# A change to a kernel

A Trainium2 kernel in raw Bass. Each change is traced through the code before it is run; then its result is given, and at the end why.

## The inputs

From the reference program:

~~~python
D_MODEL = 1024
BATCH = 1
SEQ = 256
DEPTH = 2
N_MEM = 256
D_MIX = D_MODEL
D_CONV = D_MIX // 4
D_ATTN = D_MIX // 2
D_SSM = D_MIX // 4
ATTN_HEAD_DIM = 64
ATTN_HEADS = D_ATTN // ATTN_HEAD_DIM
SB_BLOCK = 128
CONV_WIDTH = 31
SSM_GROUP = 16
SSM_GROUPS = D_SSM // SSM_GROUP
SSM_STATE = 64
MEM_HEADS = 4
MEM_HEAD_DIM = D_MODEL // MEM_HEADS
PEER_HEADS = 8
PEER_KEYS = 128
PEER_EXPERTS = PEER_KEYS * PEER_KEYS
PEER_QDIM = 256
PEER_HALF = PEER_QDIM // 2
PEER_TOPK = 16
PEER_CHUNK = 128
D_IN = 2 * D_CONV + 3 * D_ATTN + D_SSM
EPS = 1e-6
kernel_name = 'hybrid_conv_sba_s5_peer_block'
_drawn_inputs = setup_inputs
def setup_inputs(seed: int = 0) -> dict:
    key = jax.random.key(seed)
    ks = iter(jax.random.split(key, 48))
    f32 = jnp.float32
    def nrm(shape, scale):
        return jax.random.normal(next(ks), shape, f32) * scale
    def gain(shape):
        return 1.0 + nrm(shape, 0.02)
    L = DEPTH
    G, P, H = SSM_GROUPS, SSM_STATE, SSM_GROUP
    return {
        'x': nrm((BATCH, SEQ, D_MODEL), 1.0),
        'mem': nrm((BATCH, N_MEM, D_MODEL), 1.0),
        'norm_mix_g': gain((L, D_MODEL)),
        'w_in': nrm((L, D_MODEL, D_IN), D_MODEL ** -0.5),
        'conv_w': nrm((L, CONV_WIDTH, D_CONV), CONV_WIDTH ** -0.5),
        'conv_b': nrm((L, D_CONV), 0.02),
        'conv_ln_g': gain((L, D_CONV)),
        'conv_ln_b': nrm((L, D_CONV), 0.02),
        'ssm_lambda_re': -0.5 + nrm((L, G, P), 0.01),
        'ssm_lambda_im': math.pi * jnp.arange(P, dtype=f32) + nrm((L, G, P), 0.01),
        'ssm_log_dt': jax.random.uniform(next(ks), (L, G), f32, math.log(1e-3), math.log(1e-1)),
        'ssm_b_re': nrm((L, G, P, H), (2.0 * H) ** -0.5),
        'ssm_b_im': nrm((L, G, P, H), (2.0 * H) ** -0.5),
        'ssm_c_re': nrm((L, G, H, P), (2.0 * P) ** -0.5),
        'ssm_c_im': nrm((L, G, H, P), (2.0 * P) ** -0.5),
        'ssm_d': nrm((L, D_SSM), 1.0),
        'ssm_glu_w': nrm((L, D_SSM, D_SSM), D_SSM ** -0.5),
        'ssm_glu_b': nrm((L, D_SSM), 0.02),
        'grp_norm_g': gain((L, D_MIX)),
        'w_out': nrm((L, D_MIX, D_MODEL), D_MIX ** -0.5),
        'norm_mem_g': gain((L, D_MODEL)),
        'mem_norm_g': gain((L, D_MODEL)),
        'w_mq': nrm((L, D_MODEL, D_MODEL), D_MODEL ** -0.5),
        'w_mkv': nrm((L, D_MODEL, 2 * D_MODEL), D_MODEL ** -0.5),
        'w_mo': nrm((L, D_MODEL, D_MODEL), D_MODEL ** -0.5),
        'norm_ffn_g': gain((L, D_MODEL)),
        'peer_wq': nrm((L, D_MODEL, PEER_HEADS * PEER_QDIM), D_MODEL ** -0.5),
        'peer_sub_keys': nrm((L, PEER_HEADS, 2, PEER_KEYS, PEER_HALF), PEER_HALF ** -0.5),
        'peer_u': nrm((L, PEER_EXPERTS, D_MODEL), D_MODEL ** -0.5),
        'peer_v': nrm((L, PEER_EXPERTS, D_MODEL), 0.5),
        'final_norm_g': gain((D_MODEL,)),
    }
def setup_inputs(seed=0):
    import zlib
    import numpy as np
    out = dict(_drawn_inputs(seed))
    spreads = {}
    factors = {'ssm_lambda_re': 7.879,
     'ssm_glu_b': 3.126,
     'norm_mem_g': 3.785,
     'mem_norm_g': 3.515,
     'final_norm_g': 2.763}
    for name, (base, spread) in spreads.items():
        noise = np.random.default_rng([zlib.crc32(name.encode()), seed]).standard_normal(out[name].shape)
        drawn = base * np.exp(spread * noise) if base else spread * noise
        out[name] = __import__('jax').numpy.asarray(drawn.astype(out[name].dtype))
    for name, factor in factors.items():
        out[name] = (out[name] * factor).astype(out[name].dtype)
    return out
~~~

## The kernel

This version passes the check below. Parts that the changes do not touch are left out, as marked.

~~~python
import math
import concourse.bass as bass
from concourse import mybir
from contextlib import ExitStack
F32 = mybir.dt.float32
BF16 = mybir.dt.bfloat16
U32 = mybir.dt.uint32
I32 = mybir.dt.int32
ALU = mybir.AluOpType
ACT = mybir.ActivationFunctionType
AXX = mybir.AxisListType.X
P = 128
S = 256
NC = S // P
D = 1024
KT = D // P
L = 2
M = 256
EPS = 1e-6
CH = 256
CT = CH // P
TAPS = 31
HALO = TAPS - 1
AH, AD = 8, 64
G, GH, GP = 16, 16, 64
ST = G * GP // P
MH, MD = 4, 256
PH, NK, TOP = 8, 128, 16
EXPERTS = NK * NK
BIG = 1e30
GONE = -3e38
MAGIC = 1.5 * 2 ** 23
TURN = 6.2831845
PI2 = (6.28125, 0.0019350051879882812, 3.019916050561733e-07)
BW = 256
LIN = (["u", "val", "gate"] + ["q"] * 2 + ["k"] * 2 + ["v"] * 2 + ["mk"] * 4 + ["mv"] * 4
       + ["out"] * 4 + ["mq"] * 4 + ["mo"] * 4 + ["wq"] * 8)
NLIN = len(LIN)
NBLK = NLIN + 1
FIRST = {s: LIN.index(s) for s in LIN}
PRM, _at = {}, 0
for _n, _w in (("conv_w", CT * TAPS), ("conv_b", 2), ("ln_g", 2), ("ln_b", 2), ("ssm_d", 2), ("glu_b", 2),
               ("grp_g", KT), ("mix_g", KT), ("mem_g", KT), ("memn_g", KT), ("ffn_g", KT), ("lam_re", ST), ("lam_im", ST),
               ("log_dt", ST), ("b", 512), ("c", 512), ("glu_w", 512)):
    PRM[_n] = (_at, _at + _w)
    _at += _w
NPRM = _at
NVEC = PRM["b"][0]
RING = 3
EARLY = 32
WIDE = 10
AHEAD = 1
STAY = 2
POCKET = WIDE + STAY + 2
SLOTS = 9
DIAGS = 4
WARM = 3
TP = P + 1
PER = PH * TOP
NST = L * NC
NG = NST * PER
G0 = 100
BEGIN = [0] + [G0 + PER * i + 4 for i in range(NST - 1)]
LAST = G0 + NG + 8
NEVER = 10 ** 9
LATER = [0] + [5] * (NST - 1)
def att_tick(ci, g, step):
    return BEGIN[ci] + 31 + 4 * g + step if ci else (30, 31, 32, 32, 33, 34, 35, 36)[step] + 3 * g
KEYS_AT = [[15, 15] + [13 + i * 27 // 18 for i in range(2, 14)] + [32, 32, 34, 35, 37, 38] + [40 + i for i in range(8)]
           + [53 + i for i in range(4)],
           [113 + i * 3 // 4 for i in range(32)]]
MIX_AT = [6 + i if i < 6 else 12 + (i - 6) * 3 // 2 for i in range(18)]
MQ_AT = [59 + i * 3 // 2 for i in range(8)]
SSM_LATER = [6, 0, 0, 0]
HEADS = [[0, 1, 2, 3], [5, 0, 7, 6, 1, 4, 2, 3], [0, 1, 2, 3, 4], [7, 0, 1, 2, 6, 5, 3, 4]]
KEPT = [[3, 4], [3, 4]]
POCKETS = [[6, 5], [6, 5]]
WQ_AT = [[89, 91, 93, 95], [94 + i * 5 // 2 for i in range(8)],
         [94 + 4 * i for i in range(5)], [94, 98] + [106 + 8 * i for i in range(6)]]
def late_heads(ci):
    if ci % NC == 0:
        return []
    return [(h, TOP * h - 25) for h in range(PH) if h not in HEADS[ci - 1]]
def turned_anew(ci, h):
    return h == late_heads(ci)[0][0] or (ci, h) == (1, PH - 1)
TAKER = ["vector" if (n < 16 or 104 <= n < 144) and n % 8 in (2, 4, 7)
         or n < NG - PER and 44 <= n % PER < 60 and n % 4 == 2 else "tensor" for n in range(NG)]
TAKEN = [TAKER[:n].count(TAKER[n]) for n in range(NG)]
FINAL = [G0 + PER * (NST - 1) + 14, G0 + PER * NST + 3]
SINGLE = NG - 4
HELD = {2: 8, 3: 7}
SLOT = [n % 7 for n in range(20)] + [(6, 8, 0, 1, 7, 2, 3, 4, 5)[n % 9] for n in range(NG - 20)]
USED = [SLOT[:n].count(SLOT[n]) for n in range(NG)]
def in_slot_before(n):
    return max(k for k in range(n) if SLOT[k] == SLOT[n])
def back(ap):
    (pstep, pn), (step, n) = ap.ap
    return bass.AP(ap.tensor, ap.offset + step * (n - 1), [[pstep, pn], [-step, n]])
def begun(pieces):
    return [[next(p, NEVER), p] for p in pieces]
def go_on(strands, tick):
    for s in strands:
        while s[0] <= tick:
            s[0] = next(s[1], NEVER)
def build(nc, x_d, mem_d, blocks_d, prm_d, rows_d, experts0_d, experts1_d, out_d):
    ctx = ExitStack()
    with ctx:
        def sb(name, shape, dt=F32):
            return ctx.enter_context(nc.sbuf_tensor(name, shape, dt))
        def sem(name):
            return ctx.enter_context(nc.semaphore(name))
        x = sb("x", [P, NC, D])
        slots = sb("slots", [P, SLOTS, 2 * D])
        ring = sb("ring", [P, RING, KT * BW])
        kept = sb("kept", [P, STAY, KT * BW])
        prm = sb("prm", [P, NPRM])
        keys = sb("keys", [P, 2 * PH, NK])
        scores = sb("scores", [P, PH, 2 * NK])
        htok = sb("htok", [P, 2, D])
        T = sb("phasor", [P, ST, 2, TP])
        cneg = sb("cneg", [P, ST, 32])
        kv = sb("kv", [P, KT * BW])
        kT = kv[:, 0:4 * S].rearrange("p (t s) -> p t s", t=4)
        vt = kv[:, 4 * S:].rearrange("p (c n) -> p c n", c=NC)
        memK = sb("memK", [P, KT, M])
        memV = sb("memV", [P, 2, D])
        hT = sb("hT", [P, KT, P])
        W_ = sb("w", [P, 2 * ST * TP])
        pr_ = sb("products", [P, 2048])
        uT = sb("uT", [P, CT, P])
        va = sb("va", [P, CT, P])
        sg = sb("sg", [P, CT, P])
        pad = sb("pad", [P, CT, HALO + P])
        qT = sb("qT", [P, 4, P])
        ident = sb("ident", [P, P])
        mask = sb("mask", [P, P], BF16)
        ident16 = sb("ident16", [P, P], BF16)
        onec = sb("onec", [P, 1])
        zero = sb("zero", [P, 1])
        epsb = sb("epsb", [P, 1])
# ... lines 141 to 191 left out
        W = W_[:, 0:2 * ST * P].rearrange("p (t r s) -> p t r s", t=ST, r=2)
# ... lines 193 to 221 left out
        bank = [ctx.enter_context(nc.psum_tensor(f"bank{i}", [P, 512], F32)) for i in range(8)]
        def prm_of(name):
            a, b = PRM[name]
            return prm[:, a:b]
        def gain(name, i):
            a = PRM[name][0] + i
            return prm[:, a:a + 1]
        Bl = prm_of("b").rearrange("p (a r n) -> p a r n", a=2, r=2)
        Cl = prm_of("c").rearrange("p (t r n) -> p t r n", t=ST, r=2)
        gluw = prm_of("glu_w").rearrange("p (k n) -> p k n", k=CT)
        const_ok = sem("const_ok")
        x_in = [sem(f"x_in{c}") for c in range(NC)]
        mem_in = sem("mem_in")
        prm_in = sem("prm_in")
        mats_in = sem("mats_in")
        keys_in = sem("keys_in")
        rows_in = sem("rows_in")
        loaded = [sem(f"loaded{s}") for s in range(POCKET + 2)]
        arrived = [sem(f"arrived{s}") for s in range(SLOTS)]
        pair_used = sem("pair_used")
        filled = [sem(f"filled{b}") for b in range(8)]
        emptied = [sem(f"emptied{b}") for b in range(8)]
        act_step = sem("act_step")
        warm_ready = sem("warm_ready")
        norm_root = sem("norm_root")
        norm_rs = sem("norm_rs")
        norm_diag = sem("norm_diag")
# ... lines 249 to 260 left out
        conv_root = sem("conv_root")
        turned = sem("turned")
        h_left = sem("h_left")
        h_right = sem("h_right")
# ... lines 265 to 270 left out
        ssm_squared = sem("ssm_squared")
# ... lines 272 to 300 left out
        order, spots, free_at = [], [], {}
        second = []
        stays = {}
        def place(ci, what):
            l, c = divmod(ci, NC)
            h = what - FIRST["wq"]
            if c == 0 and h in KEPT[l]:
                return WIDE + KEPT[l].index(h)
            if c == 0 and h in POCKETS[l]:
                return POCKET + POCKETS[l].index(h)
            if ci == 1 and what < 2:
                return WIDE + STAY + what
            if ci == 1 and what in HELD:
                return place_of_slot(HELD[what])
            r = sum(p < WIDE for p, _ in spots) - sum(l == 0 and c and n in HELD for (l, n), c in zip(order, second))
            if EARLY - 2 * RING <= r < EARLY:
                r += RING if r < EARLY - RING else -RING
            return (r + AHEAD) % WIDE if r < EARLY else (r - EARLY) % RING
        def lain(j):
            p, n = spots[j]
            return spots.index((p, n - 1)) if n else None
        def slot_at(p):
            return 2 + (p - RING + 4) % (WIDE - RING)
        def place_of_slot(s):
            return next(p for p in range(RING, WIDE) if slot_at(p) == s)
        def home(p):
            if p < RING:
                return ring[:, p, :]
            if p < WIDE:
                return slots[:, slot_at(p), :]
            if p < WIDE + STAY:
                return kept[:, p - WIDE, :]
            if p < POCKET:
                return (W_, pr_)[p - WIDE - STAY][:, 0:KT * BW]
            if p == POCKET:
                return kv[:, :]
            return T[:, :, :, :].rearrange("p t r s -> p (t r s)")[:, 0:KT * BW]
        lateT = W_[:, 1024:2048].rearrange("p (t s) -> p t s", t=KT)
        def late_home(ci, h):
            return hT if (ci, h) == (1, PH - 1) else lateT
        block = ctx.enter_context(nc.Block())
        @block.tensor
        def _(eng):
            mm = nc.tensor.matmul
            contents = [0] * 8
            pairs_used = [0]
            def fill(b, name):
                if contents[b]:
                    eng.wait_ge(emptied[b], contents[b])
                turn[name] = (b, contents[b])
                contents[b] += 1
            def read_out(name):
                b, n = turn[name]
                eng.wait_ge(emptied[b], n + 1)
            def take(ci, what, whole=True):
# ... lines 356 to 359 left out
                p = place(ci, what)
                j = len(order)
                spots.append((p, sum(p == q for q, _ in spots)))
                order.append((l, what))
                second.append(c)
                if c == 0 and what >= FIRST["wq"] and (what - FIRST["wq"] in KEPT[l]
                                                       or what - FIRST["wq"] not in HEADS[ci]):
                    stays[l, what] = j
                if whole:
                    eng.wait_ge(loaded[p], 16 * (spots[j][1] + 1))
                return home(p), j
            def free_with(j, b):
                free_at[j] = (filled[b], contents[b])
            def free_alone(j, last):
                last.then_inc(pair_used, 1)
                pairs_used[0] += 1
                free_at[j] = (pair_used, pairs_used[0])
            def half(b, w, src, a, rest=None):
                for k in range(KT):
                    if k == KT // 2 and rest:
                        read_out(rest)
                        if rest == ("mix norm", 1, 0):
                            eng.wait_ge(loaded[spots[0][0]], 16)
                    last = mm(bank[b][:, a * P:(a + 1) * P], w[:, k, a * P:(a + 1) * P], src[:, k, :],
                              start=k == 0, stop=k == KT - 1)
                return last
            def norm_turn(ci, name, src):
                for i in range(2):
                    if i and (name, ci) == ("mix norm", 0):
                        eng.wait_ge(x_right, 1)
                    fill(5 + i, (name, i, ci))
                    for a in range(4):
                        last = nc.tensor.transpose(bank[5 + i][:, a * P:(a + 1) * P],
                                                   src[:, (4 * i + a) * P:(4 * i + a + 1) * P], ident[:, :])
                    last.then_inc(filled[5 + i], 1)
            def warm():
                eng.wait_ge(warm_ready, 1)
                for _ in range(WARM):
                    mm(bank[0][:, :], cands[:, 0:P], cands[:, :], start=True, stop=True)
                for _ in range(2):
                    mm(bank[0][:, 0:P], cands[:, 0:P], cands[:, 0:P], start=True, stop=True)
            def mix_lins(ci):
# ... lines 402 to 410 left out
                for n in range(9):
# ... lines 412 to 428 left out
                    else:
# ... lines 430 to 440 left out
                        else:
                            free_with(j, 3)
                            last.then_inc(filled[3], 1)
            def ssm(ci):
                l, c = divmod(ci, NC)
                at = BEGIN[ci] + SSM_LATER[ci]
                by, bg = (2, 5) if ci == 0 else (7, 2)
                for j in (0, 2):
                    yield at + 9 + 4 * j
                    if j == 0:
                        read_out(("lin", 0, ci))
                        eng.wait_ge(mats_in, 16 * (l + 1))
                    for e in range(2):
                        fill(5 + e, ("drive", j + e, ci))
# ... lines 455 to 462 left out
                for pair in ((0, 1), (2,), (3,)) if ci else ((0, 1), (2, 3)):
                    j = pair[-1]
                    yield at + 27 + 2 * j
                    if pair[0] == 0:
                        fill(by, ("ssm y", ci))
                        eng.wait_ge(cbar_ready, 3 * (l + 1))
                    eng.wait_ge(turned, 2 * (4 * ci + j + 1))
                    for a in range(2):
                        for n in range(4 if ci else 2):
# ... lines 472 to 552 left out
            def group_sums(ci):
# ... lines 554 to 556 left out
                eng.wait_ge(attn_squared, 2 * (ci + 1))
                eng.wait_ge(ssm_squared, CT * (ci + 1))
                for i in range(4):
                    mm(bank[4][:, 0:1], sq[:, 2 + i, :], onec[:, :], start=i == 0, stop=i == 3)
# ... lines 561 to 568 left out
                last.then_inc(filled[7], 1)
            def two_rows(ci, n, src, first, b, start, stop):
                w, j = take(ci, n)
                w = w.rearrange("p (k n) -> p k n", k=2)
# ... lines 573 to 584 left out
            def out_lins(ci):
# ... lines 586 to 588 left out
                for i, (b, first, start, stop, ticks) in enumerate(((2, 2, True, False, (41 + late, 43 + late)),
# ... lines 590 to 598 left out
                    if i == 2:
                        eng.wait_ge(ssm_squared, CT * (ci + 1))
                    if i == 3:
                        eng.wait_ge(conv_squared, CT * (ci + 1))
# ... lines 603 to 662 left out
            def mo_lins(ci):
                l = ci // NC
                at = BEGIN[ci] + LATER[ci]
                for i in range(4):
                    yield at + (73, 76, 79, 82)[i]
                    if i == 0:
                        for d in range(2):
                            fill(2 + d, ("mo", d, ci))
                    if i % 2 == 0:
                        read_out(("mem o", i // 2, ci))
                    for _ in two_rows(ci, FIRST["mo"] + i, moT, 2 * i, 2, i == 0, i == 3):
                        yield at + (74, 77, 80, 83)[i]
            def gain_rows(layer, name, banks=(5, 6)):
                eng.wait_ge(rows_in, 16 * (layer + 1))
                for i in range(2):
                    b = banks[i]
                    fill(b, ("gain", i, name))
                    for a in range(4):
                        k = 4 * i + a
                        last = mm(bank[b][:, a * P:(a + 1) * P], ident[0:KT, k:k + 1].to_broadcast([KT, P]),
                                  gains[:, :], start=True, stop=True)
                    last.then_inc(filled[b], 1)
            def final_gains(c):
                yield FINAL[c] - (3, 19)[c]
                gain_rows(L, ("final", c))
# ... lines 688 to 715 left out
            def half_scores(i):
                name = (("keys a", 0, 0), ("keys b", 0, 0))[i]
                fill(5 + i, name)
                mm(bank[5 + i][:, i * NK:(i + 1) * NK], pqT[:, 0, i, :], keys[:, i, :], start=True, stop=True)\
                    .then_inc(filled[5 + i], 1)
# ... lines 721 to 738 left out
                def scores_of(k):
                    g = heads[k]
                    if k == 0:
                        eng.wait_ge(keys_in, 16 * (l + 1))
                    read_out(("wq", g, ci))
                    b = 5 + k % 2 if ci else (5, 6, 5, 6, 4, 7)[k - 1]
                    fill(b, ("keys", g, ci))
                    for i in range(2):
                        last = mm(bank[b][:, i * NK:(i + 1) * NK], pqT[:, k % 2, i, :], keys[:, 2 * g + i, :],
                                  start=True, stop=True)
                    last.then_inc(filled[b], 1)
# ... lines 750 to 889 left out
            for ci in range(NST):
                strands += [mix_lins(ci), ssm(ci), conv(ci), attention(ci), out_lins(ci), group_sums(ci),
                            mem_part(ci), mem_attention(ci), mo_lins(ci), late_queries(ci), queries(ci)]
            strands = begun(strands + [mem_keys(l) for l in range(L)] + [final_gains(c) for c in range(NC)])
            for tick in range(LAST):
                go_on(strands, tick)
                n = tick - G0 - 2
                if 0 <= n < NG and TAKER[n] == "tensor":
                    add_expert(n)
        @block.sync
        def _(eng):
            def full(name):
                b, n = turn[name]
                eng.wait_ge(filled[b], n + 1)
            def read_out(name):
                b, n = turn[name]
                eng.wait_ge(emptied[b], n + 1)
            nc.sync.dma_start(x[:, 0, :], x_d[0:P, :]).then_inc(x_in[0], 16)
            stage = 0
            issue = [j for j in range(len(order)) if spots[j][0] < POCKET]
            for j in range(len(order)):
                if spots[j][0] >= POCKET:
                    l, p = order[j][0], spots[j][0]
                    first = FIRST["mq"] if p == POCKET else FIRST["out"] + 3
                    behind = max(k for k in range(j) if order[k] == (l, first))
                    issue.insert(issue.index(behind), j)
            for j in [j for j in issue if order[j][0] == 0 and second[j] and order[j][1] in HELD]:
                issue.remove(j)
                issue.insert(next(i for i, k in enumerate(issue) if second[k]), j)
            for j in [j for j in issue if order[j][0] == 0 and WIDE <= spots[j][0] < WIDE + STAY]:
                issue.remove(j)
                issue.insert(next(i for i, k in enumerate(issue) if second[k]), j)
            behind = next(j for j in issue if spots[j][0] == WIDE + STAY + 1)
            at = issue.index(behind)
            issue[at:at + RING] = issue[at + 1:at + RING] + [behind]
            for j in issue:
                l, n = order[j]
                what = LIN[n]
                if what == "u" and j:
                    stage += 1
                    if stage == 2:
                        full(("gain", 1, 1))
                        nc.sync.dma_start(gains[:, :], rows_d[1, :, :]).then_inc(rows_in, 16)
                        full(("keys", HEADS[1][-1], 1))
                        nc.sync.dma_start(keys[:, :, :].rearrange("p t n -> p (t n)"),
                                          blocks_d[NBLK + NLIN, :, :]).then_inc(keys_in, 16)
                if j == 2:
                    nc.sync.dma_start(memX[0][:, :, :], mem_d.rearrange("(m p) d -> p m d", p=P))\
                        .then_inc(mem_in, 16)
                if j == 3:
                    nc.sync.dma_start(gains[:, :], rows_d[0, :, :]).then_inc(rows_in, 16)
                    nc.sync.dma_start(prm[:, NVEC:], prm_d[0, :, NVEC:]).then_inc(mats_in, 16)
                if j == 5:
                    nc.sync.dma_start(x[:, 1, :], x_d[P:S, :]).then_inc(x_in[1], 16)
                if n == FIRST["mo"] and stage == 0:
                    nc.sync.dma_start(keys[:, :, :].rearrange("p t n -> p (t n)"), blocks_d[NLIN, :, :])\
                        .then_inc(keys_in, 16)
                if n == FIRST["mq"] + 2 and stage == 1:
                    read_out(("mem norm", 1, 1))
                    nc.sync.dma_start(prm[:, 0:NVEC], prm_d[1, :, 0:NVEC]).then_inc(prm_in, 16)
                    nc.sync.dma_start(prm[:, NVEC:], prm_d[1, :, NVEC:]).then_inc(mats_in, 16)
                if n == FIRST["wq"] + 2 and stage == 1:
                    full(("mo", 1, 1))
                    nc.sync.dma_start(memX[1][:, :, :], mem_d.rearrange("(m p) d -> p m d", p=P))\
                        .then_inc(mem_in, 16)
                p, _ = spots[j]
                if lain(j) is not None:
                    done, count = free_at[lain(j)]
                    eng.wait_ge(done, count)
                if p == WIDE + STAY:
                    full(("mem t", 1, 0))
                if p == WIDE + STAY + 1:
                    full(("mo", 1, 0))
                if p == POCKET:
                    full(("att o", 1, NC * l + 1))
                if p == POCKET + 1:
                    full(("ssm y", NC * l + 1))
                if j == 0:
                    left = KT * BW // 2
                    nc.sync.dma_start(home(p)[:, 0:left], blocks_d[n, :, 0:left]).then_inc(u_left, 16)
                    nc.sync.dma_start(prm[:, 0:NVEC], prm_d[0, :, 0:NVEC]).then_inc(prm_in, 16)
                    nc.sync.dma_start(home(p)[:, left:], blocks_d[n, :, left:]).then_inc(loaded[p], 16)
                    continue
                nc.sync.dma_start(home(p), blocks_d[l * NBLK + n, :, :]).then_inc(loaded[p], 16)
            full(("gain", 1, NST - 1))
            eng.wait_ge(dot_ready, NG - PER + 4)
            nc.sync.dma_start(gains[:, :], rows_d[L, :, :]).then_inc(rows_in, 16)
            for c in range(NC):
                for i, ready in enumerate((out_left, out_right)):
# ... lines 979 to 981 left out
                    if (c, i) == (0, 0):
                        eng.wait_ge(dot_ready, NG)
                    nc.sync.dma_start(out_d[c * P:(c + 1) * P, i * 512:(i + 1) * 512],
                                      outs[c][:, i * 512:(i + 1) * 512]).then_inc(stored, 16)
            eng.wait_ge(stored, 16 * 2 * NC)
# ... lines 987 to 1024 left out
        def _(eng):
            act = nc.scalar.activation
            own = [0]
            def step(ins):
                own[0] += 1
                ins.then_inc(act_step, 1)
                eng.wait_ge(act_step, own[0])
            def full(name):
                b, n = turn[name]
                eng.wait_ge(filled[b], n + 1)
                return bank[b]
            def done(ins, name):
                ins.then_inc(emptied[turn[name][0]], 1)
            def root_ahead():
                act(ahead[:, :], epsb[:, :], ACT.Sqrt)
            def root_of_x(ci, aside=False):
                c = ci % NC
                step(act(squares1 if aside else squares, x[:, c, :], ACT.Square, accum_out=ss[:, :]))
                act(root[:, :], ss[:, :], ACT.Sqrt, scale=1.0 / D, bias=epsb[:, :]).then_inc(norm_root, 1)
            def with_gains(ci, name, g, i):
                src = full((name, i, ci))
                for a in range(4):
                    last = act(hT[:, 4 * i + a, :], src[:, a * P:(a + 1) * P], ACT.Copy, scale=gain(g, 4 * i + a))
                done(last, (name, i, ci))
            def pair_of(name):
                return full(name)[:, 0:2 * P].rearrange("p (a s) -> p a s", a=2)
# ... lines 1051 to 1108 left out
            def attention(ci):
# ... lines 1110 to 1115 left out
                for step_ in range(5):
# ... lines 1117 to 1136 left out
                    if g >= 0 and g % 2:
# ... lines 1138 to 1144 left out
                        done(last, name)
            def ssm(ci):
                at = BEGIN[ci] + SSM_LATER[ci]
                yield at + 35
# ... lines 1149 to 1160 left out
                for i in range(CT):
                    act(sq[:, 6 + i, :], ys[:, i, :], ACT.Square, scale=1 / 16)
                    act(yT[:, 6 + i, :], ys[:, i, :], ACT.Copy, scale=gain("grp_g", 6 + i)).then_inc(ssm_squared, 1)
            def groups(ci):
                at = BEGIN[ci]
                yield at + (52 if ci else 48)
                name = ("sums", ci)
                done(act(groot[:, 0:2], full(name)[:, 0:2], ACT.Sqrt, bias=epsb[:, :]), name)
                yield at + (52 if ci else 48)
                name = ("conv sum", ci)
                done(act(groot[:, 2:3], full(name)[:, 0:1], ACT.Sqrt, bias=epsb[:, :]), name)
# ... lines 1172 to 1248 left out
                def scores_of(k):
                    g = heads[k]
                    name = ("keys", g, ci)
                    if ci > 1 or ci and g:
                        eng.wait_ge(scores_read, 2 * (PH * (ci - 1) + g))
                    done(act(scores[:, g, :], full(name)[:, 0:2 * NK], ACT.Copy), name)
# ... lines 1255 to 1327 left out
            def phasors(l):
                at = BEGIN[l]
                for n, i in enumerate((1, 0)):
                    yield at + (15 + n if l == 0 else SETUP_TICK[1](ANGLE_OP[1]) + 1)
                    eng.wait_ge(angle_ready, 2 * l + n + 1)
                    act(T[:, :, i, :], T[:, :, i, :], ACT.Sin, scale=TURN).then_inc(phasor_ready, 1)
            def gates():
                for q in range(NST * PH):
# ... lines 1336 to 1343 left out
                    else:
                        act(nbest[:, j, :], best[:, j, 0:1], ACT.Copy, scale=-1.0).then_inc(best_negated, 1)
                        eng.wait_ge(best_negated, q - len(HEADS[0]) + 1)
                        act(gexp[:, j, :], best[:, j, :], ACT.Exp, bias=nbest[:, j, :], accum_out=gsum[:, j, :])\
                            .then_inc(gexp_ready, 1)
# ... lines 1349 to 1366 left out
            def diagonal(n):
                q, k = divmod(n, TOP)
                i = TAKEN[n]
                if i >= DIAGS:
                    eng.wait_ge(slot_used, i - DIAGS + 1)
                act(diag[:, i % DIAGS, :], ident[:, :], ACT.Copy, scale=coef[:, q % 2, k:k + 1])\
                    .then_inc(diag_ready, 1)
# ... lines 1374 to 1410 left out
        def _(eng):
# ... lines 1412 to 1414 left out
            def stt(out, in0, scalar, in1, op0=ALU.mult, op1=ALU.mult):
                return v.scalar_tensor_tensor(out=out, in0=in0, scalar=scalar, in1=in1, op0=op0, op1=op1)
            def did(ins):
                own[0] += 1
                ins.then_inc(v_done, 1)
            def step(ins):
                did(ins)
                eng.wait_ge(v_done, own[0])
            def full(name):
                b, n = turn[name]
                eng.wait_ge(filled[b], n + 1)
                return bank[b]
            def read_out(name):
                b, n = turn[name]
                eng.wait_ge(emptied[b], n + 1)
            def done(ins, name):
                ins.then_inc(emptied[turn[name][0]], 1)
            def sm(i):
                return sp_[:, i, :]
            def exp_small(dst, x_, k, r):
                yield v.tensor_scalar(k, x_, 1.4426950408889634, MAGIC, ALU.mult, ALU.add)
                yield v.tensor_scalar(k, k, -MAGIC, -126.0, ALU.add, ALU.max)
                yield v.tensor_scalar(k, k, 127.0, None, ALU.min)
                yield stt(r, k, -0.693145751953125, x_, ALU.mult, ALU.add)
                yield stt(r, k, -1.428606765330187e-06, r, ALU.mult, ALU.add)
                yield v.tensor_scalar(dst, r, 1.0 / 5040, None, ALU.mult)
                for c in (1.0 / 720, 1.0 / 120, 1.0 / 24, 1.0 / 6, 0.5, 1.0):
                    yield stt(dst, dst, c, r, ALU.add, ALU.mult)
                yield v.tensor_scalar(powi[:, :], k, 127.0, 8388608.0, ALU.add, ALU.mult)
                yield stt(dst, dst, 1.0, powi[:, :].bitcast(F32), ALU.add, ALU.mult)
            lre, lim, dt, ang, turns = sm(0), sm(1), sm(2), sm(3), sm(6)
            uhi, ulo, decay = sm(7), sm(8), sm(9)
            def setup_ops(l):
# ... lines 1448 to 1472 left out
                if l:
                    full(("wq", POCKETS[0][1], 1))
                for q, i in ((0.0, 1), (0.25, 0)):
                    yield v.tensor_scalar(near, phase, q, MAGIC, ALU.add, ALU.add)
                    yield v.tensor_scalar(near, near, -MAGIC, None, ALU.add)
                    stt(T[:, :, i, :], phase, q, near, ALU.add, ALU.subtract).then_inc(angle_ready, 1)
                    eng.wait_ge(angle_ready, 2 * l + 2 - i)
                    yield None
                yield None
                eng.wait_ge(phasor_ready, 2 * (l + 1))
                eng.wait_ge(mats_in, 16 * (l + 1))
                co, si = T[:, :, 0, 1], T[:, :, 1, 1]
                fr, fi = sm(13), sm(14)
                yield v.tensor_tensor(sm(15), decay, co, ALU.mult)
                yield v.tensor_scalar(sm(15), sm(15), -1.0, None, ALU.add)
                yield v.tensor_tensor(sm(16), decay, si, ALU.mult)
                yield v.tensor_tensor(sm(17), lre, lre, ALU.mult)
                yield v.tensor_tensor(sm(18), lim, lim, ALU.mult)
                yield v.tensor_tensor(sm(17), sm(17), sm(18), ALU.add)
                yield v.reciprocal(sm(17), sm(17))
                yield v.tensor_tensor(fr, sm(15), lre, ALU.mult)
                yield v.tensor_tensor(sm(18), sm(16), lim, ALU.mult)
                yield v.tensor_tensor(fr, fr, sm(18), ALU.add)
                yield v.tensor_tensor(fr, fr, sm(17), ALU.mult)
                yield v.tensor_tensor(fi, sm(16), lre, ALU.mult)
                yield v.tensor_tensor(sm(18), sm(15), lim, ALU.mult)
                yield v.tensor_tensor(fi, fi, sm(18), ALU.subtract)
                yield v.tensor_tensor(fi, fi, sm(17), ALU.mult)
                cf, cg = cfg[l]
                yield v.tensor_tensor(cf, Cl[:, :, :, :], fr.unsqueeze(2).unsqueeze(3).to_broadcast([P, ST, 2, 32]),
                                      ALU.mult)
                yield v.tensor_tensor(cg, Cl[:, :, :, :], fi.unsqueeze(2).unsqueeze(3).to_broadcast([P, ST, 2, 32]),
                                      ALU.mult)
                v.tensor_tensor(Cl[:, :, 0, :], cf[:, :, 0, :], cg[:, :, 1, :], ALU.subtract).then_inc(cbar_ready, 1)
                v.tensor_tensor(cneg[:, :, :], cg[:, :, 1, :], cf[:, :, 0, :], ALU.subtract).then_inc(cbar_ready, 1)
                stt(Cl[:, :, 1, :], cg[:, :, 0, :], -1.0, cf[:, :, 1, :], ALU.mult, ALU.subtract)\
                    .then_inc(cbar_ready, 1)
            def setup(l):
                at = BEGIN[l]
                n = 0
                yield at + SETUP_TICK[l](0)
                if l == 0:
                    eng.wait_ge(const_ok, CONSTS)
                eng.wait_ge(prm_in, 16 * (l + 1))
                for ins in setup_ops(l):
                    if ins is not None:
                        step(ins)
                    n += 1
                    yield at + SETUP_TICK[l](n)
            def norms(ci):
                l, c = divmod(ci, NC)
# ... lines 1524 to 1558 left out
            def mem_norm(l):
                if l == 0:
                    yield BEGIN[l] + 8
                    eng.wait_ge(mem_in, 16)
                    for m in range(2):
                        v.tensor_tensor_reduce(out=htok[:, 0, :], in0=memX[0][:, m, :], in1=memX[0][:, m, :],
                                               scale=1.0, scalar=0.0, op0=ALU.mult, op1=ALU.add,
                                               accum_out=mss[:, m:m + 1]).then_inc(mem_squared, 1)
                        eng.wait_ge(mem_squared, m + 1)
                yield BEGIN[l] + (9 if l == 0 else 99)
                eng.wait_ge(mem_root, l + 1)
                v.reciprocal(mrs[:, :], mroot[:, :]).then_inc(mem_rs, 1)
            def ssm(ci):
                l, c = divmod(ci, NC)
                at = BEGIN[ci] + SSM_LATER[ci]
                def scan(t, i):
                    a = 0.0 if c == 0 else ini[:, t, i:i + 1]
                    return v.tensor_tensor_scan(W[:, t, i, :], decay[:, t:t + 1].to_broadcast([P, P]), W[:, t, i, :],
                                                a, ALU.mult, ALU.add)
# ... lines 1578 to 1597 left out
                for j in range(4):
# ... lines 1599 to 1614 left out
                    for i in range(2):
# ... lines 1616 to 1619 left out
                        else:
                            ins.then_inc(turned, 1)
                    if ci == 0:
                        eng.wait_ge(v_done, own[0])
                        a, b = pr[:, j % 2, 0, :, :, :], pr[:, j % 2, 1, :, :, :]
                        v.tensor_tensor(a[:, :, 0, :], a[:, :, 0, :], b[:, :, 1, :], ALU.subtract).then_inc(turned, 1)
                        v.tensor_tensor(a[:, :, 1, :], a[:, :, 1, :], b[:, :, 0, :], ALU.add).then_inc(turned, 1)
                yield at + 34
                name = ("ssm y", ci)
# ... lines 1629 to 1636 left out
            def conv(ci):
# ... lines 1638 to 1646 left out
                read_out(("lin", 2, ci))
                v.tensor_tensor(pad[:, :, HALO:], va[:, :, :], sg[:, :, :], ALU.mult).then_inc(padded, 1)
                before = ci * (CT * TAPS - 1)
                for n in range(CT * TAPS):
# ... lines 1651 to 1822 left out
            def last_eight(i, src):
                ins = v.match_replace(cur2[:, i, :], tops[:, i, 0:8], src, GONE)
                ins.then_inc(emptied[turn["keys " + "ab"[i], 0, 0][0]], 1)
                read_out(("keys " + "ab"[i], 0, 0))
                yield v.max(tops[:, i, 8:16], cur2[:, i, :])
                yield None
                yield v.max_index(topi[:, i, 8:16], tops[:, i, 8:16], cur2[:, i, :])
                yield None
# ... lines 1831 to 1847 left out
            def dot_of(n):
                q, k = divmod(n, TOP)
                ph = n // PER
                s = SLOT[n]
                eng.wait_ge(arrived[s], 16 * (USED[n] + 1))
                v.tensor_tensor_reduce(out=slots[:, s, 0:D], in0=slots[:, s, 0:D], in1=htok[:, ph % 2, :],
                                       scale=1.0, scalar=0.0, op0=ALU.mult, op1=ALU.add,
                                       accum_out=dot[:, q % 2, k:k + 1]).then_inc(dot_ready, 1)
            def gate_factor(q):
                j = q % 2
                eng.wait_ge(gexp_ready, q + 1)
                v.reciprocal(ginv[:, j, :], gsum[:, j, :]).then_inc(gate_ready, 1)
            def add_slot(n):
                q, k = divmod(n, TOP)
                xs = x[:, n // PER % NC, :]
                eng.wait_ge(coef_ready, n + 1)
                if TAKEN[n]:
                    eng.wait_ge(slot_added, TAKEN[n])
                stt(xs, slots[:, SLOT[n], D:2 * D], coef[:, q % 2, k:k + 1], xs, ALU.mult, ALU.add)\
                    .then_inc(slot_added, 1)
# ... lines 1868 to 1882 left out
            def add_last_right():
                eng.wait_ge(slot_used, TAKER.count("tensor"))
                xs = x[:, NC - 1, 512:]
                v.tensor_tensor(xs, bank[1][:, :], xs, ALU.add).then_inc(x_added, 1)
# ... lines 1887 to 1907 left out
            for ci in range(NST):
                strands += [norms(ci), attention(ci), ssm(ci), conv(ci), mixed(ci), mem_attention(ci)]
            for l in range(L):
                strands += [setup(l), mem_norm(l)]
# ... lines 1912 to 1928 left out
CONSTS = 11
BEST_OP = 8
def route_tick(q, n):
    if q == 0:
        return 94
    if q == 1:
        return G0 + (n - 1) * 3 // 4
    if q == PH * (NST - 1) or q % PH not in HEADS[q // PH]:
        return G0 + TOP * (q - 1) + 1 + (n - 1) // 2
    return G0 + TOP * (q - 1) - 6 + (n - 1)
SETUP_TICK = [lambda n: 2 if n < 6 else 5 if n < 16 else 6 + n // 8 if n < 56 else 20, lambda n: 71 + n // 3 if n < 49 else 98 + (n - 49) // 3 if n < 56 else 102 + (n - 56) // 4]
ANGLE_OP = (51, 54)
def kernel(**inputs):
    import numpy as np
    import concourse.bacc as bacc
    from concourse import mybir
    from concourse.bass_utils import run_bass_kernel_spmd as run
    a = {k: np.asarray(v) for k, v in inputs.items()}
    def tiles(w):
        return np.swapaxes(w.reshape(*w.shape[:-1], -1, P), -1, -2)
    w = a["w_in"]
    o = 2 * CH
    qw, kw, vw = (w[:, :, o + i * 512:o + (i + 1) * 512] for i in range(3))
    def columns(*ws):
        m = np.concatenate(ws, axis=2)
        n = m.shape[2] // BW
        return m.reshape(L, KT, P, n, BW).transpose(0, 3, 2, 1, 4).reshape(L, n, P, KT * BW)
    def wide(m):
        n = m.shape[2] // 512
        return m.reshape(L, 2, KT // 2, P, n, 512).transpose(0, 4, 1, 3, 2, 5).reshape(L, 2 * n, P, KT * BW)
    def rows(m):
        return m.reshape(L, KT // 2, 2, P, D).transpose(0, 1, 3, 2, 4).reshape(L, KT // 2, P, 2 * D)
    keys = a["peer_sub_keys"].transpose(0, 4, 1, 2, 3).reshape(L, 1, P, 2 * PH * NK)
    blocks = [columns(w[:, :, o + 3 * 512:], w[:, :, 0:CH], w[:, :, CH:2 * CH], qw, kw), wide(vw),
              columns(a["w_mkv"][:, :, 0:D]), wide(a["w_mkv"][:, :, D:2 * D]),
              rows(a["w_out"]), columns(a["w_mq"]), rows(a["w_mo"]), columns(a["peer_wq"]), keys]
    blocks = np.ascontiguousarray(np.concatenate(blocks, axis=1)).reshape(L * NBLK, P, KT * BW)
    b = np.stack([a["ssm_b_re"], a["ssm_b_im"]], 1).reshape(L, 2, 2, 4, 2, GP, GH)
    bd = np.zeros((L, 4, 2, GH, 2, 2, 2, GP), np.float32)
    c = np.stack([a["ssm_c_re"], a["ssm_c_im"]], 1).reshape(L, 2, ST, 2, GH, GP)
    cd = np.zeros((L, 2, GP, ST, 2, 2, GH), np.float32)
    for g in range(2):
        bd[:, :, g, :, :, :, g, :] = b[:, :, :, :, g].transpose(0, 3, 5, 2, 1, 4)
        cd[:, g, :, :, :, g, :] = c[:, :, :, g].transpose(0, 4, 2, 1, 3)
    parts = {
        "b": bd.reshape(L, P, 512), "c": cd.reshape(L, P, 512),
        "glu_w": a["ssm_glu_w"].reshape(L, CT, P, CH).transpose(0, 2, 1, 3).reshape(L, P, 512),
        "conv_w": a["conv_w"].reshape(L, TAPS, CT, P).transpose(0, 3, 2, 1).reshape(L, P, CT * TAPS),
        "conv_b": tiles(a["conv_b"]), "ln_g": tiles(a["conv_ln_g"]), "ln_b": tiles(a["conv_ln_b"]),
        "ssm_d": tiles(a["ssm_d"]), "glu_b": tiles(a["ssm_glu_b"]), "grp_g": tiles(a["grp_norm_g"]),
        "mix_g": tiles(a["norm_mix_g"]), "mem_g": tiles(a["norm_mem_g"]), "memn_g": tiles(a["mem_norm_g"]),
        "ffn_g": tiles(a["norm_ffn_g"]),
        "lam_re": tiles(a["ssm_lambda_re"].reshape(L, G * GP)),
        "lam_im": tiles(a["ssm_lambda_im"].reshape(L, G * GP)),
        "log_dt": tiles(np.repeat(a["ssm_log_dt"], GP, axis=1)),
    }
    prm = np.ascontiguousarray(np.concatenate([parts[n] for n in PRM], axis=2))
    gains = np.concatenate([a["norm_ffn_g"], a["final_norm_g"][None]], axis=0)
    gains = np.ascontiguousarray(gains.reshape(L + 1, KT, P))
    experts = np.concatenate([a["peer_u"], a["peer_v"]], axis=2)
    arrays = {"x_rows": np.ascontiguousarray(a["x"][0]), "mem_rows": np.ascontiguousarray(a["mem"][0]),
              "w_blocks": blocks, "small": prm, "gain_rows": gains}
    for l in range(L):
        arrays[f"expert_rows{l}"] = np.ascontiguousarray(experts[l])
    nc = bacc.Bacc("TRN2", target_bir_lowering=False, num_devices=1, dynamic_dma_scratch_size=4096)
    args = [nc.dram_tensor(n, v.shape, mybir.dt.from_np(v.dtype), kind="ExternalInput").ap()
            for n, v in arrays.items()]
    out = nc.dram_tensor("out_rows", (S, D), mybir.dt.float32, kind="ExternalOutput").ap()
    build(nc, *args, out)
    got = run(nc, [arrays], core_ids=[0]).results[0]["out_rows"]
    return np.ascontiguousarray(got.reshape(1, S, D))
~~~

## The check

Each version is built for the chip and then run in the instruction-level simulator with its race detector on. The run must end, and the outputs must be finite and agree with the reference within bounds. A version can fail by a data race, a semaphore race, a deadlock, NaN or inf, wrong values, a read of memory that it has not written, or a refusal by the build. The simulator fills memory that was never written with NaN and refuses most reads of bytes that still belong to an earlier tile. The race detector takes semaphore waits and drains, with what follows from them, as order. Queue order serves between TensorE's matmuls and transposes, except in the row-tile case below; on another engine it does not order a compute instruction's write after an earlier compute instruction's read, whatever the distance. It also counts as data races, when nothing orders them, two engines on one PSUM bank and 32-partition quadrant, reads included; two matmuls from different row tiles of one tiling mode into one bank and quadrant; and two Pool instructions in which different Q7 cores both read or both write the same 16 partitions, the cores being counted from each operand's start partition. A wait on an engine's compute instruction covers its earlier compute instructions. Most reads of SBUF or PSUM bytes last written under another tensor's name are refused, padding included.

## Change 1, to the kernel above

~~~diff
--- before.py
+++ after.py
@@ -47,9 +47,9 @@
 NPRM = _at
 NVEC = PRM["b"][0]
 RING = 3
-EARLY = 32
+EARLY = 31
 WIDE = 10
-AHEAD = 1
+AHEAD = 2
 STAY = 2
 POCKET = WIDE + STAY + 2
 SLOTS = 9
@@ -72,11 +72,11 @@
 MIX_AT = [6 + i if i < 6 else 12 + (i - 6) * 3 // 2 for i in range(18)]
 MQ_AT = [59 + i * 3 // 2 for i in range(8)]
 SSM_LATER = [6, 0, 0, 0]
-HEADS = [[0, 1, 2, 3], [5, 0, 7, 6, 1, 4, 2, 3], [0, 1, 2, 3, 4], [7, 0, 1, 2, 6, 5, 3, 4]]
-KEPT = [[3, 4], [3, 4]]
-POCKETS = [[6, 5], [6, 5]]
+HEADS = [[0, 1, 2, 3], [4, 0, 5, 7, 6, 1, 2, 3], [0, 1, 2, 3], [7, 0, 1, 2, 6, 5, 3, 4]]
+KEPT = [[2, 3], [2, 3]]
+POCKETS = [[6, 4, 5], [6, 4, 5]]
 WQ_AT = [[89, 91, 93, 95], [94 + i * 5 // 2 for i in range(8)],
-         [94 + 4 * i for i in range(5)], [94, 98] + [106 + 8 * i for i in range(6)]]
+         [94 + 4 * i for i in range(4)], [94, 98] + [106 + 8 * i for i in range(6)]]
 def late_heads(ci):
     if ci % NC == 0:
         return []
@@ -113,7 +113,7 @@
         slots = sb("slots", [P, SLOTS, 2 * D])
         ring = sb("ring", [P, RING, KT * BW])
         kept = sb("kept", [P, STAY, KT * BW])
-        prm = sb("prm", [P, NPRM])
+        prm = sb("prm", [P, NPRM + 2 * CT * P])
         keys = sb("keys", [P, 2 * PH, NK])
         scores = sb("scores", [P, PH, 2 * NK])
         htok = sb("htok", [P, 2, D])
@@ -127,8 +127,8 @@
         hT = sb("hT", [P, KT, P])
         W_ = sb("w", [P, 2 * ST * TP])
         pr_ = sb("products", [P, 2048])
-        uT = sb("uT", [P, CT, P])
-        va = sb("va", [P, CT, P])
+        uT = prm[:, NPRM:NPRM + CT * P].rearrange("p (t s) -> p t s", t=CT)
+        va = prm[:, NPRM + CT * P:].rearrange("p (t s) -> p t s", t=CT)
         sg = sb("sg", [P, CT, P])
         pad = sb("pad", [P, CT, HALO + P])
         qT = sb("qT", [P, 4, P])
@@ -236,7 +236,7 @@
         mats_in = sem("mats_in")
         keys_in = sem("keys_in")
         rows_in = sem("rows_in")
-        loaded = [sem(f"loaded{s}") for s in range(POCKET + 2)]
+        loaded = [sem(f"loaded{s}") for s in range(POCKET + 3)]
         arrived = [sem(f"arrived{s}") for s in range(SLOTS)]
         pair_used = sem("pair_used")
         filled = [sem(f"filled{b}") for b in range(8)]
@@ -334,7 +334,9 @@
                 return (W_, pr_)[p - WIDE - STAY][:, 0:KT * BW]
             if p == POCKET:
                 return kv[:, :]
-            return T[:, :, :, :].rearrange("p t r s -> p (t r s)")[:, 0:KT * BW]
+            if p == POCKET + 1:
+                return T[:, :, :, :].rearrange("p t r s -> p (t r s)")[:, 0:KT * BW]
+            return prm[:, NVEC:NVEC + KT * BW]
         lateT = W_[:, 1024:2048].rearrange("p (t s) -> p t s", t=KT)
         def late_home(ci, h):
             return hT if (ci, h) == (1, PH - 1) else lateT
@@ -911,7 +913,7 @@
                 if spots[j][0] >= POCKET:
                     l, p = order[j][0], spots[j][0]
                     first = FIRST["mq"] if p == POCKET else FIRST["out"] + 3
-                    behind = max(k for k in range(j) if order[k] == (l, first))
+                    behind = next(k for k in range(len(order)) if order[k] == (l, first) and second[k])
                     issue.insert(issue.index(behind), j)
             for j in [j for j in issue if order[j][0] == 0 and second[j] and order[j][1] in HELD]:
                 issue.remove(j)
@@ -938,7 +940,7 @@
                         .then_inc(mem_in, 16)
                 if j == 3:
                     nc.sync.dma_start(gains[:, :], rows_d[0, :, :]).then_inc(rows_in, 16)
-                    nc.sync.dma_start(prm[:, NVEC:], prm_d[0, :, NVEC:]).then_inc(mats_in, 16)
+                    nc.sync.dma_start(prm[:, NVEC:NPRM], prm_d[0, :, NVEC:]).then_inc(mats_in, 16)
                 if j == 5:
                     nc.sync.dma_start(x[:, 1, :], x_d[P:S, :]).then_inc(x_in[1], 16)
                 if n == FIRST["mo"] and stage == 0:
@@ -947,8 +949,10 @@
                 if n == FIRST["mq"] + 2 and stage == 1:
                     read_out(("mem norm", 1, 1))
                     nc.sync.dma_start(prm[:, 0:NVEC], prm_d[1, :, 0:NVEC]).then_inc(prm_in, 16)
-                    nc.sync.dma_start(prm[:, NVEC:], prm_d[1, :, NVEC:]).then_inc(mats_in, 16)
-                if n == FIRST["wq"] + 2 and stage == 1:
+                if (l, n) == (1, FIRST["mk"]):
+                    full(("wq", POCKETS[0][2], 1))
+                    nc.sync.dma_start(prm[:, NVEC:NPRM], prm_d[1, :, NVEC:]).then_inc(mats_in, 16)
+                if n == FIRST["wq"] + 1 and stage == 1:
                     full(("mo", 1, 1))
                     nc.sync.dma_start(memX[1][:, :, :], mem_d.rearrange("(m p) d -> p m d", p=P))\
                         .then_inc(mem_in, 16)
@@ -963,7 +967,9 @@
                 if p == POCKET:
                     full(("att o", 1, NC * l + 1))
                 if p == POCKET + 1:
-                    full(("ssm y", NC * l + 1))
+                    eng.wait_ge(turned, 2 * 4 * (NC * l + 2))
+                if p == POCKET + 2:
+                    eng.wait_ge(ssm_squared, CT * (NC * l + 2))
                 if j == 0:
                     left = KT * BW // 2
                     nc.sync.dma_start(home(p)[:, 0:left], blocks_d[n, :, 0:left]).then_inc(u_left, 16)
@@ -1480,7 +1486,6 @@
                     yield None
                 yield None
                 eng.wait_ge(phasor_ready, 2 * (l + 1))
-                eng.wait_ge(mats_in, 16 * (l + 1))
                 co, si = T[:, :, 0, 1], T[:, :, 1, 1]
                 fr, fi = sm(13), sm(14)
                 yield v.tensor_tensor(sm(15), decay, co, ALU.mult)
@@ -1499,6 +1504,7 @@
                 yield v.tensor_tensor(fi, fi, sm(18), ALU.subtract)
                 yield v.tensor_tensor(fi, fi, sm(17), ALU.mult)
                 cf, cg = cfg[l]
+                eng.wait_ge(mats_in, 16 * (l + 1))
                 yield v.tensor_tensor(cf, Cl[:, :, :, :], fr.unsqueeze(2).unsqueeze(3).to_broadcast([P, ST, 2, 32]),
                                       ALU.mult)
                 yield v.tensor_tensor(cg, Cl[:, :, :, :], fi.unsqueeze(2).unsqueeze(3).to_broadcast([P, ST, 2, 32]),
@@ -1936,7 +1942,7 @@
     if q == PH * (NST - 1) or q % PH not in HEADS[q // PH]:
         return G0 + TOP * (q - 1) + 1 + (n - 1) // 2
     return G0 + TOP * (q - 1) - 6 + (n - 1)
-SETUP_TICK = [lambda n: 2 if n < 6 else 5 if n < 16 else 6 + n // 8 if n < 56 else 20, lambda n: 71 + n // 3 if n < 49 else 98 + (n - 49) // 3 if n < 56 else 102 + (n - 56) // 4]
+SETUP_TICK = [lambda n: 2 if n < 6 else 5 if n < 16 else 6 + n // 8 if n < 56 else 20, lambda n: 71 + n // 3 if n < 49 else 98 + (n - 49) // 3 if n < 56 else 102 + (n - 56) // 4 if n < 71 else 109 + (n - 71) // 2]
 ANGLE_OP = (51, 54)
 def kernel(**inputs):
     import numpy as np
~~~

### Trace

1. Hunks in order.
   - `EARLY` 32→31 and `AHEAD` 1→2 alter the place arithmetic.
   - `HEADS`, `KEPT`, `POCKETS` and `WQ_AT` change: kept heads 2 and 3, pocket heads 6, 4 and 5, and four early heads in ci 2.
   - `prm` grows by 512 columns; `uT` and `va` become views of it.
   - `loaded` gets 17 semaphores.
   - `home` gains a prm pocket, place 16.
   - `behind` is now the second chunk's load.
   - The layer-0 matrix load is bounded by `NPRM`; the layer-1 one moves to mk. The `memX[1]` trigger moves to wq+1.
   - T's pocket waits on `turned`, prm's on `ssm_squared`.
   - Vector's `mats_in` wait moves to `cf`. Setup ticks from n=71 are delayed.

2. Shapes. The vectors take 62+10+40+24 = 136, so `NVEC`=136. Three matrices of 512 give `NPRM`=1672. The new width is 1672+512=2184. `uT` is 1672:1928 and `va` is 1928:2184, both 256 wide and split as [2,128]. The pocket `prm[:, 136:2184]` is exactly 2048 columns. `prm[:, NVEC:NPRM]` has 1536 columns, matching `prm_d`. SBUF growth is 2048 B minus the two removed 1024 B tensors, so zero. All the bytes keep the name `prm`, so the name rule is kept.

3. Places. Chunk 0 of layer 0 takes 9+20=29 blocks, then heads 0 and 1 outside kept and pockets: r=0..30, so 31 is right (formerly head 2 made 32). First: r=0 gives place 2, `ring[:, 2]`, read back through `spots[0][0]`. Middle: r=24 gives place 6, slot 2. Last: r=25,26,27 become 28,29,30, places 0,1,2; r=28,29,30 become 25,26,27, places 7,8,9. After that r=31 gives ring 0, whose `lain` is r=25. The tail has the same shape as before. HELD uses places 5 and 4, previously held by r=23 and r=22, and `lain` finds those. Slots 0 and 1 stay outside the places. The gathers' waits on slots are left out.

4. Heads. Late heads of ci 1 remain 4..7; ci 3 now has 4..7 instead of 5..7. Is head 4 late enough in ci 3? Its tick is 360+39=399 and the route for q=20 starts at 100+16·19+1=405. In ci 1 they are 143 and 149, the same distance of 6. `turned_anew` takes `late_heads(ci)[0][0]`=4 in both. `WQ_AT[2]` has four entries for four heads. `late_queries` is left out. The `scores_read` wait for (ci 1, g=4) asks for 8, which routes of chunk 0 reach before tick 198; g=7 at about 205 asks for 14, from routing that starts at 197. No backwards dependence appears.

5. Issue order. Head 4 is taken at +39, before the second out+3 is taken, so the old `max(k<j)` would find chunk 0's load. The new `next(... second[k])` finds the intended one. The order is out+1, out+2, head 4, head 5, out+3. Can sync hang? Head 4 waits `turned` ≥ 16, which is 2·4·2 after all four j of ci 1; PE reaches its drives at +9 and +17, well before it blocks on `loaded[15]` at +39. out+1 and out+2 reuse ring places of K/V blocks consumed earlier. Head 5 waits `ssm_squared` ≥ 4; its chain needs the ssm only, and the out block that takes ssm rows waits for that semaphore anyway. out+3 follows it. The queue moves. For layer 1 the values are 32 and 8, with the same structure.

6. T pocket. Are T's readers covered by `turned`? The ssm's last use of T is in the products whose final instructions increment `turned`; PE's waits use the same counts. Some product lines are left out. T is rewritten in `setup_ops(1)` after `full(("wq", POCKETS[0][1], 1))`, now head 4, the T head. Its late use at +39 precedes chunk 1's use at +94 on PE, so both are covered.

7. Prm pocket, write side. `b` is read by the drives, `c` by ssm y, `glu_w` by the glu matmul, `uT` by drive and skip. `ssm_squared` comes from ACT after `ys` exists, so it follows all of these. `va` is read by `v.tensor_tensor(pad..., va, sg...)`. Is that before? The conv start and exact tick are left out; the product is needed before the 62 taps, and vector's ssm skip step is at +34. A wait on an engine's compute instruction covers its earlier compute instructions, so the ordering holds if that product is earlier, as its place before the taps suggests. No printed line reads `va` by that name afterwards.

8. Prm pocket, release side. Head 5 is read late at +55 and again at `WQ_AT[1][2]`=99, tick 203. The ci 2 evacuation into `uT`/`va` follows a lin filled by PE after tick 232; its `filled` wait covers PE's earlier reads, which waited for `loaded[16]`. The layer-1 matrices wait for `full(("wq", 5, 1))`, so the DMA follows the same reads. Gains in 0:136 are disjoint, and so is the `prm_in` DMA.

9. Matrix load position. mk of layer 1 comes after heads 7, 0 and 1 in the ring. Sync has issued head 1 (whose predecessor is mo's last block) before waiting on head 5, and PE's head 5 needs only heads already loaded: 4, 0, 5. No cycle. The 15 scalar ops before `cf` read `T`, `decay`, `lre` and `lim`, none in the matrices. `cf` is the first `Cl` reader and the wait now stands before it. PE's ssm waits `mats_in` ≥ 32 and `cbar_ready` ≥ 6. Vector's stall at +109 is later than PE's +99.

10. `memX[1]`. Stays now include heads 2..7, so chunk 1 reloads only 0 and 1; wq+2 would never occur in stage 1, and wq+1 does, once. `full(("mo", 1, 1))` is unchanged. If the buffer overlaps `lateT`, heads 4..6 run at +39, +55 and +71 before mo ends, and head 7 uses `hT`. The `memX[1]` address is left out.

11. Kept heads. Layer-0 heads 2 and 3 are moved before the first second-chunk load, hence before PE's later needs are blocked. Layer 1 reuses places 10 and 11 through `lain`, with `free_at` updated at chunk 1's use through `stays`. Pockets reuse the same mechanism.

12. Weighing: no fault was reached. The riskiest access is the head 5 DMA over `b`, `c`, `glu_w`, `uT` and `va`. It is closed by `eng.wait_ge(ssm_squared, CT * (NC * l + 2))`, with the reverse side closed by `full(("wq", POCKETS[0][2], 1))`. Residual doubt lies in left-out conv lines that might use `va` late and in the hidden aliases. The forecast is that the version passes.

Verdict before the run: it passes the check (chance of passing: 77 in 100).

### Result

The version passed the check. It also gave the right result on a Trainium2 chip.

## Why change 1 passed

A near version deadlocked:

~~~text
DeadlockException: Deadlock detected!
simulate(): machine quiescent with 21 timeline(s) still parked — deadlock:
  Core 0: SP waits for DVE, DVE waits for PE, PE waits for SP.
  Core 0: SP is stuck at I-4609 (DMACopy, kernel.py:979): turned (Sem169) is 8 and must be >= 16. DVE I-11295 (TensorTensor, kernel.py:1623) would add 1, but comes 256 instructions after I-10912, where DVE is stuck; 23 more instructions would add to it.
  Core 0: DVE is stuck at I-10912 (EventSemaphore, just before kernel.py:1422): filled5 (Sem140) is 6 and must be >= 7. PE I-475 (Matmult, kernel.py:577) would add 1, but comes 2 instructions after I-473, where PE is stuck; 48 more instructions would add to it.
[cut]
~~~

From that version to this one:

~~~diff
--- before.py
+++ after.py
@@ -73,5 +73,5 @@
 MQ_AT = [59 + i * 3 // 2 for i in range(8)]
 SSM_LATER = [6, 0, 0, 0]
-HEADS = [[0, 1, 2, 3], [4, 0, 5, 7, 6, 1, 2, 3], [0, 1, 2, 3], [7, 0, 1, 4, 6, 5, 2, 3]]
+HEADS = [[0, 1, 2, 3], [4, 0, 5, 7, 6, 1, 2, 3], [0, 1, 2, 3], [7, 0, 1, 2, 6, 5, 3, 4]]
 KEPT = [[2, 3], [2, 3]]
 POCKETS = [[6, 4, 5], [6, 4, 5]]
@@ -914,5 +914,5 @@
                     l, p = order[j][0], spots[j][0]
                     first = FIRST["mq"] if p == POCKET else FIRST["out"] + 3
-                    behind = max(k for k in range(j) if order[k] == (l, first))
+                    behind = next(k for k in range(len(order)) if order[k] == (l, first) and second[k])
                     issue.insert(issue.index(behind), j)
             for j in [j for j in issue if order[j][0] == 0 and second[j] and order[j][1] in HELD]:
~~~

The easiest place to break was where the sync queue issues head 4's load into the `T` pocket. That load now waits for `turned` ≥ 2·4·2 = 16 in layer 0, which needs chunk 1's ssm. Head 4 is used late at 16·4−25 = +39 of chunk 1, before that chunk takes `FIRST["out"] + 3` (its first out block is at 41 + `late`). Its index j is therefore lower than that block's. `max(k for k in range(j) ...)` finds chunk 0's block and puts the wait in front of chunk 0's own out load.

The message fits: SP is stuck with `turned` at 8 = 2·4·1, chunk 0's full count. It waits for DVE, DVE waits for PE on `filled5`, and PE waits for SP. PE's stuck instruction is likely the `loaded` wait for chunk 0's out+3, since the fill two instructions later is a Matmult; the message does not name the block.

`next(... and second[k])` selects chunk 1's out+3, so the wait stands behind chunk 0's loads and the chunk 1 loads its ssm needs. The `HEADS[3]` edit concerns ci 3 and cannot explain a stall at 8. Its effect alone was not run. The deciding rule comes from the code: one queue's waits hold every later load on it. The message confirms the cycle.

The trace in hindsight. The forecast was right, and step 5 decided it: it saw that head 4 is taken before the second out+3, that the old `max(k<j)` would find chunk 0's load, and that 2·4·2 = 16 needs ci 1. Recounts agree: `NVEC` 136, `NPRM` 1672, 31 early blocks, ticks 399 and 405, 15 operations before `cf`. Step 7 rested on left-out conv lines ("as its place before the taps suggests"), step 6 partly on left-out products, steps 3 and 4 on unseen gather waits and `late_queries`, and step 10 on an unseen `memX[1]` address. The simulator pass settles those doubts for the checker; the chip run gave the right result, but one run does not by itself prove the orders.

To carry over. When a preload gains a later wait and is inserted into an in-order issue queue by searching recorded uses, check which occurrence the search finds, and whether any load queued behind the wait is needed to satisfy it.
